# A change to a kernel

A Trainium2 kernel in raw Bass. Each change is traced through the code before it is run; then its result is given, and at the end why.

## The inputs

From the reference program:

~~~python
D_MODEL = 1024
BATCH = 1
SEQ = 512
DEPTH = 1
DEC_BATCH = 8
DEC_SEQ = 8
PAST_LEN = 256
PAGE_SIZE = 128
D_RNN = D_MODEL
LRU_BLOCKS = 16
LRU_BLOCK = D_RNN // LRU_BLOCKS
LRU_CONV = 4
LRU_C = 8.0
ATT_PATTERNS = ((128, 1), (512, 4), (2048, 16))
N_GROUPS = len(ATT_PATTERNS)
HEADS_PER_GROUP = 4
HEAD_DIM = 128
ATT_W = N_GROUPS * HEADS_PER_GROUP * HEAD_DIM
ATT_OUT = HEADS_PER_GROUP * HEAD_DIM
ATT_Q_BLOCK = 128
D_FF = 3 * D_MODEL
FFN_CONV = 3
N_IN = 2 * D_RNN + 3 * ATT_W + 2 * D_MODEL
IN_SPLITS = (D_RNN, 2 * D_RNN, 2 * D_RNN + ATT_W, 2 * D_RNN + 2 * ATT_W,
             2 * D_RNN + 3 * ATT_W, 2 * D_RNN + 3 * ATT_W + D_MODEL)
NORM_EPS = 1e-6
NEG_BIG = -1e30
kernel_name = 'hawk_dilated_swa_convffn_step'
~~~

The reference program's inputs, by name, type and shape:

~~~text
x_prompt: float32 [1, 512, 1024]
x_sample: float32 [8, 8, 1024]
state_lru_h: float32 [1, 8, 1024]
state_lru_conv: float32 [1, 8, 3, 1024]
cache_k_g0: float32 [1, 8, 128, 4, 128]
cache_v_g0: float32 [1, 8, 128, 4, 128]
cache_k_g1: float32 [1, 8, 256, 4, 128]
cache_v_g1: float32 [1, 8, 256, 4, 128]
cache_k_g2: float32 [1, 8, 256, 4, 128]
cache_v_g2: float32 [1, 8, 256, 4, 128]
state_ffn_conv: float32 [1, 8, 2, 6144]
norm1_g: float32 [1, 1024]
w_in: float32 [1, 1024, 8704]
conv_a_w: float32 [1, 4, 1024]
conv_a_b: float32 [1, 1024]
lru_wa: float32 [1, 16, 64, 64]
lru_ba: float32 [1, 1024]
lru_wx: float32 [1, 16, 64, 64]
lru_bx: float32 [1, 1024]
lru_lambda: float32 [1, 1024]
q_norm_g: float32 [1, 3, 128]
k_norm_g: float32 [1, 3, 128]
w_br_a: float32 [1, 1024, 1024]
w_br_b: float32 [1, 512, 1024]
w_out: float32 [1, 1024, 1024]
norm2_g: float32 [1, 1024]
w_up: float32 [1, 1024, 6144]
conv_f_w: float32 [1, 3, 6144]
conv_f_b: float32 [1, 6144]
w_down: float32 [1, 3072, 1024]
~~~

## The kernel

This version passes the check below. Parts that the changes do not touch are left out, as marked.

~~~python
from contextlib import ExitStack
import concourse.bass as bass
from concourse import mybir
F32 = mybir.dt.float32
F32R = mybir.dt.float32r
ALU = mybir.AluOpType
ACT = mybir.ActivationFunctionType
AX_X = mybir.AxisListType.X
P = 128
D = 1024
KT = D // P
SEQ = 512
NB, NT = 8, 8
NS = NB * NT
TOK = SEQ + NS
HALF = TOK // 2
PAST = 256
NG, NH, HD = 3, 4, 128
GW = NG * HD
AW = NG * NH * HD
DFF = 3 * D
FT = DFF // P
NCLS = 4
XA0, GA0, Q0, K0, V0, GTA0, GTB0 = 0, D, 2 * D, 2 * D + AW, 2 * D + 2 * AW, 2 * D + 3 * AW, 3 * D + 3 * AW
# ... lines 25 to 27 left out
C_ID, C_ONE, C_EPS, C_PM = 0, P, 2 * P, 2 * P + 1
C_SM = C_PM + 9 * P
C_N = C_SM + 4 * P + NG * NS
STRIP, SLOTS = 32, 2
DIA = SLOTS * P + NT * SLOTS
# ... lines 33 to 45 left out
NTL = 5
NSLOT = 3 * NTL
U_GA = 9 * NH
U_LRU = U_GA + KT
# ... lines 50 to 56 left out
def ring(u):
    return u % NSPL if u < U_GA else (u - U_GA) % 2
# ... lines 59 to 67 left out
def ffn_steps():
    for i in range(NPAIR):
        yield "up", i, 0
        for r in range(NRND):
# ... lines 72 to 82 stand in the diff
    w_br_a = t["w_br_a"][0].rearrange("(k p) n -> p k n", p=P)
    w_br_b = t["w_br_b"][0].rearrange("(k p) n -> p k n", p=P)
    w_out = t["w_out"][0].rearrange("(k p) n -> p k n", p=P)
    w_up = t["w_up"][0].rearrange("(k p) n -> p k n", p=P)
# ... lines 87 to 91 left out
    for hp in range(NH):
        for base in (K0, Q0, V0):
            for g in range(NG):
                units.append(cols(w_in, base + (g * NH + hp) * HD))
# ... lines 96 to 117 left out
    with ctx:
        def sem(name):
            return ctx.enter_context(nc.semaphore(name))
        def at(start, name, shape, dt=F32):
            return nc.alloc_sbuf_tensor_at(name, shape, dt, offset=start)
# ... lines 123 to 132 left out
        VEC = KT * TOK * 4
        ROW = TOK * 4
# ... lines 135 to 140 left out
        gq = at(o_small + 320, "gq", [P, NG])
        nrm = at(o_small + 352, "nrm", [P, 5, NTL * NG])
# ... lines 143 to 145 left out
        h = at(o_h, "h", [P, 2, KT, TOK], F32R)
        h_hi, h_lo = h[:, 0], h[:, 1]
        ident, ones = const[:, C_ID:C_ID + P], const[:, C_ONE:C_ONE + P]
# ... lines 149 to 151 left out
        a_qT = a_kT + NG * ROW
        a_sq = a_qT + NG * SEQ * 4
        a_gk = a_sq + GW * 4
        a_pr = a_gk + GW * 4
        a_pT = a_pr + 6 * P * 4
        a_di = a_pT + 6 * P * 4
        a_pn = a_di + 4 * DIA * 4
        a_vc = a_pn + GW * 4
        a_cT = a_vc + 16 * KB
        a_ob = a_cT + 8 * KB
# ... lines 162 to 168 stand in the diff
        q_tok = at(a_qt, "q_tok", [P, NTL, NG, HD])
        v_tok = at(a_vt, "v_tok", [P, NTL, NG, HD])
        NKC = 4
        kc = at(a_kc, "kc", [P, NKC, 4, HD])
        vc = at(a_vc, "vc", [P, NB, 4, HD])
        kcT = at(a_cT, "kcT", [P, NKC, 4 * P])
        kT = at(a_kT, "kT", [P, NG, TOK])
        qT = at(a_qT, "qT", [P, NG, SEQ])
        sq = at(a_sq, "sq", [P, GW])
        gkb = at(a_gk, "gkb", [P, GW])
# ... lines 179 to 185 stand in the diff
        att = at(a_at, "att", [P, NH, TOK])
        x_tok = at(a_vc, "x_tok", [P, NTL, D])
        x_sq = at(a_kT, "x_sq", [P, D])
        nat_v = at(a_kc, "nat_v", [V_N, D])
        g1_row = at(a_kc + 4 * KB, "g1_row", [1, D])
        gk_row = at(a_pr, "gk_row", [1, GW])
        nat_q = at(a_pT, "nat_q", [NG, HD])
        nat_f = at(a_vc, "nat_f", [F_N, 2 * DFF])
        sg_a = at(o_r, "sg_a", [P, KT, TOK])
# ... lines 195 to 198 left out
        att_hi = at(o_a, "att_hi", [P, NH, TOK], F32R)
        att_lo = at(o_a + NH * ROW, "att_lo", [P, NH, TOK], F32R)
        y_hi = at(o_a + VEC, "y_hi", [P, KT, TOK], F32R)
        y_lo = at(o_a + 2 * VEC, "y_lo", [P, KT, TOK], F32R)
        sg_b = at(o_a + 3 * VEC, "sg_b", [P, KT, TOK])
# ... lines 204 to 206 left out
        ga = at(l0 + 9632, "ga", [P, 2, TOK])
        l_y = at(l0 + 14240, "l_y", [P, TOK])
# ... lines 209 to 211 left out
        mg_lo = at(o_a, "mg_lo", [P, KT, TOK], F32R)
        mg_hi = at(l0, "mg_hi", [P, KT, TOK], F32R)
# ... lines 214 to 237 left out
        ps = [ctx.enter_context(nc.psum_tensor(f"ps{i}", [P, 1024], F32)) for i in range(4)]
        pu = [ps[1], ps[0]]
        acc = [p[:, :].rearrange("p (h n) -> p h n", h=2)[:, :, 0:HALF] for p in pu]
        TQ, SC, TRN = ps[1], ps[2], ps[3]
# ... lines 242 to 247 left out
        g_free, shift_rdy, smp_rdy, sq_rdy, ss_done = (sem(x) for x in ("g_free", "shift_rdy", "smp_rdy", "sq_rdy", "ss_done"))
# ... lines 249 to 254 left out
        tq_ps, tq_rdy, tqs_rdy = sem("tq_ps"), sem("tq_rdy"), sem("tqs_rdy")
        kv_out = [sem(f"kv_out{i}") for i in range(2 * NG)]
        s_zero = sem("s_zero")
        sc_ps, sc_read, mx_ready, p_ready, pT_ps, pT_ready = (sem(x) for x in ("sc_ps", "sc_read", "mx_ready", "p_ready", "pT_ps", "pT_ready"))
        o_ps, r_ready, o_ready, at_ps, at_ready = (sem(x) for x in ("o_ps", "r_ready", "o_ready", "at_ps", "at_ready"))
# ... lines 260 to 277 left out
        def diag(row):
            slots = row.rearrange("p (s n) -> p s n", n=P + NT)[:, :, 0:P]
            return slots.rearrange("p s (j n) -> p s j n", n=STRIP)[:, :, :, 0:NT]
        def strip(row, s, j):
            return row[:, s * P + j * STRIP:s * P + (j + 1) * STRIP]
        def strips(ap):
            used = ap.rearrange("p (j n) -> p j n", n=STRIP)[:, :, 0:SLOTS * NT]
            return used.rearrange("p j (s t) -> p s j t", t=NT)
        def by_batch(ap):
            return ap.rearrange("p (s j t) -> p s j t", s=SLOTS, t=NT)
# ... lines 288 to 297 left out
        def in_classes(b):
            return b.rearrange("p (i h r) -> p h r i", h=2, r=2)
        def group(b, w):
# ... lines 301 to 306 stand in the diff
            return TRN[:, 7 * P:8 * P]
        def key_bank(b):
            return TRN[:, 512 * (b % 2):512 * (b % 2) + 512]
        def seqs(ap, width):
            return ap.rearrange("p (b n) -> p b n", n=width)
        def done(eng, u):
            if u < U_GA:
                eng.wait_ge(tile_done, NTL * (u // 3 + 1))
            else:
                eng.wait_ge(unit_done, u - U_GA + 1)
        def freed(u):
            return (u - U_GA) // 2
# ... lines 319 to 322 left out
        def _(sp):
# ... lines 324 to 337 left out
            for r in range(2, NCLS):
                sp.dma_start(x_tok[:, r, :], x_rows[r]).then_inc(x_in[r], 16)
            sp.dma_start(x_tok[0:NS, NCLS, :], x_srows).then_inc(x_in[NCLS], 16)
# ... lines 341 to 346 left out
        def _(pool):
            for rows, name in ((slice(V_CW, V_CB), "conv_a_w"), (slice(V_CB, V_BA), "conv_a_b"),
                               (slice(V_BA, V_BX), "lru_ba"), (slice(V_BX, V_LAM), "lru_bx"),
                               (slice(V_LAM, V_N1), "lru_lambda"), (slice(V_N1, V_N2), "norm1_g"),
                               (slice(V_N2, V_SC), "norm2_g")):
                src = t[name]
# ... lines 353 to 358 stand in the diff
            pool.dma_start(nat_f[F_B:F_S, :], t["conv_f_b"]).then_inc(s_nat_f, 16)
            pool.dma_start(nat_f[F_S:F_N, :], t["state_ffn_conv"][0].rearrange("b s d -> (b s) d")).then_inc(s_nat_f, 16)
            def cached(dst, name, hp, b0, bn, s):
# ... lines 362 to 376 left out
            def store(hp, kv, g):
                buf = v_tok if kv else k_tok
                o_p, o_s = out[4 + 2 * g + kv][0, 0], out[13 + 2 * g + kv]
                s = kv_out[2 * g + kv]
                dst = o_p[:, hp, :].rearrange("(i r) d -> i r d", r=NCLS)
                pool.dma_start(dst, buf[P - SEQ // 16:P, 0:4, g, :] if g == 0 else buf[:, 0:4, g, :]).then_inc(s, 16)
                pool.dma_start(o_s[0, :, :, hp, :].rearrange("b t d -> (b t) d"), buf[0:NS, 4, g, :]).then_inc(s, 16)
# ... lines 384 to 389 left out
            for hp in range(NH):
# ... lines 391 to 399 left out
                pool.wait_ge(smp_rdy, 3 * hp + 3)
# ... lines 401 to 408 left out
            for buf, name in ((wa, "lru_wa"), (wx, "lru_wx")):
                src = t[name][0].rearrange("(c j) d e -> j d c e", j=2)
                for j in range(2):
                    pool.dma_start(buf[64 * j:64 * j + 64, :, 64 * j:64 * j + 64], src[j]).then_inc(gw_in, 16)
            pool.wait_ge(at_ready, 5 * NH)
# ... lines 414 to 417 left out
            for c in range(KT):
# ... lines 419 to 421 left out
                pool.tensor_tensor(a_2[:, :], a_a[:, :], a_a[:, :], ALU.mult).then_inc(a2_rdy, 1)
# ... lines 423 to 426 left out
            pool.dma_start(x_tok2[1][0:NS, 1, :], x_srows).then_inc(x2_in, 16)
# ... lines 428 to 440 left out
            for m in range(KT):
# ... lines 442 to 444 left out
                pool.dma_start(out[1].rearrange("b t d -> (b t) d")[:, m * P:(m + 1) * P],
                               y_tok[0:NS, 4, m * P:(m + 1) * P]).then_inc(y_out, 16)
# ... lines 447 to 452 left out
        def _(pe):
            mm, tr = pe.matmul, pe.transpose
            def row_tile(hp, s, between={}, weights={}):
                tl, B, r = hp * NSLOT + s, 3 * hp + s // NTL, s % NTL
# ... lines 457 to 460 left out
                if tl >= 2:
                    if (tl - 2) % NTL == NTL - 1:
                        pe.wait_ge(smp_rdy, (tl - 2) // NTL + 1)
                    else:
                        pe.wait_ge(g_free, rows_tiles(tl - 2))
                if tl < NTL:
                    pe.wait_ge(h_lo_rdy, tl + 2 if tl else 1)
# ... lines 468 to 483 left out
            def unit(u, x_hi, x_lo, ready=None, between={}):
                looped_unit(u, nkt[u], parts(u), freed(u), x_hi, x_lo, ready, between)
            def looped_unit(u, n, split, free, x_hi, x_lo, ready=None, between={}):
                w = w_s[:, ring(u), :, :, :]
                pe.wait_ge(lo_ready, split)
# ... lines 489 to 501 left out
            def x_to_features(r):
                if r >= 2:
                    pe.wait_ge(h_lo_rdy, r)
                bank = TRN if r % 2 else TQ
                rows = NS if r == NCLS else P
                for c in range(KT):
                    if c == 0 or (r == 0 and c == KT // 2):
                        pe.wait_ge(x_norm, r + 2 if r else 1 + 2 * c // KT)
                    last = tr(bank[:, c * rows:(c + 1) * rows], x_tok[0:rows, r, c * P:(c + 1) * P], ident[0:rows, 0:rows])
# ... lines 511 to 513 left out
            def warm(n):
                for _ in range(n):
                    mm(TRN[:, 512:512 + GW], sq[:, 0:P], sq[:, :], start=True, stop=True)
            def vector_rows():
                pe.wait_ge(s_nat, 16 * 9)
                for c in range(KT):
                    last = tr(TRN[:, c * V_N:(c + 1) * V_N], nat_v[:, c * P:(c + 1) * P], ident[0:V_N, 0:V_N])
                last.then_inc(vt_ps, 1)
            def ffn_vector_rows():
                pe.wait_ge(s_nat_f, 48)
                pe.wait_ge(vt_ready, 1)
                for a in range(2):
                    for c in range(FT):
                        last = tr(TRN[:, 512 * a + c * F_N:512 * a + (c + 1) * F_N],
                                  nat_f[:, (a * FT + c) * P:(a * FT + c + 1) * P], ident[0:F_N, 0:F_N])
                last.then_inc(vt_ps, 1)
# ... lines 530 to 543 stand in the diff
                if b == 0:
                    pe.wait_ge(vt_ready, 2)
                    if hp:
                        pe.wait_ge(at_ready, 5 * hp)
                if n >= 2:
                    pe.wait_ge(kcT_rdy[n % 2], n // 2)
                for i in range(4):
                    last = tr(key_bank(b)[:, i * P:(i + 1) * P], kc[:, n % NKC, i, :], ident)
                last.then_inc(kcT_ps, 1)
            def cached_scores(hp, s):
                n = hp * NB + 4 * s + 3
# ... lines 555 to 563 stand in the diff
                                  start=(s == 0 and g == 0), stop=(s == SLOTS - 1), skip_group_check=True)
# ... lines 565 to 573 stand in the diff
                pe.wait_ge(sc_read, e)
                if i == 1:
                    pe.wait_ge(tq_rdy, 6 * hp + 6)
                rows = slice(r * P, (r + 1) * P)
                mm(SC[:, 0:SEQ], qT[:, 0, rows], kT[:, 0, 0:SEQ], start=True, stop=True)
                mm(SC[:, SEQ:SEQ + P], qT[:, 1, rows], kT[:, 1, rows], start=True, stop=True)
                mm(SC[:, SEQ + P:SEQ + 2 * P], qT[:, 2, rows], kT[:, 2, rows], start=True, stop=True).then_inc(sc_ps, 1)
            def probs_T(hp, i):
                e = hp * 5 + i
# ... lines 583 to 589 stand in the diff
                else:
                    for n in range(4):
                        tr(TRN[:, n * P:(n + 1) * P], prob[:, n * P:(n + 1) * P], ident)
                    for g in range(NG):
                        last = tr(TRN[0:NS, 512 + g * P:512 + (g + 1) * P], prob[:, 512 + g * NS:512 + (g + 1) * NS], ident)
                last.then_inc(pT_ps, 1)
            def values(hp, i):
# ... lines 597 to 603 stand in the diff
                else:
# ... lines 605 to 611 stand in the diff
                    for s in range(SLOTS):
                        for n in range(4):
                            for j in range(4):
                                last = mm(o_bank()[j * STRIP:(j + 1) * STRIP, :], strip(dia[:, n, :], s, j),
                                          vc[:, 4 * s + j, n, :], start=False, stop=(s == SLOTS - 1 and n == 3),
                                          skip_group_check=True)
                last.then_inc(o_ps, 1)
            def out_T(hp, i):
                e = hp * 5 + i
# ... lines 621 to 626 stand in the diff
                 "A": cached_scores, "B": lambda hp, s: cached_scores(hp - 1, 1), "S": lambda hp, i: scores(hp - 1, i),
                 "P": lambda hp, i: probs_T(hp - 1, i), "V": lambda hp, i: values(hp - 1, i),
                 "O": lambda hp, i: out_T(hp - 1, i), "X": lambda hp, r: x_to_features(r),
                 "N": lambda hp, i: (vector_rows, ffn_vector_rows)[i]()}[step[0]](hp, int(step[1]))
# ... lines 631 to 634 left out
            for a in range(2):
                last = mm(SC[:, 512 * a:512 * a + 512], ones[0:1, :], g1_row[0:1, 512 * a:512 * a + 512], start=True, stop=True)
# ... lines 637 to 639 left out
            mm(gbank(1), ones[0:1, :], gk_row[0:1, :], start=True, stop=True)
            tr(ps[0][:, 512 + GW:512 + GW + NG], nat_q[:, :], ident[0:NG, 0:NG]).then_inc(row_ps, 1)
            warm(1)
            for hp in range(NH):
                for s in range(NSLOT):
                    steps = dict(OWN_PE.get(s, {}))
                    if hp:
                        steps.update(NEXT_PE.get(s, {}))
                    elif s in X_AT:
                        steps[X_AT[s]] = f"X{s + 1}"
                    elif s == 6:
                        steps[2] = "N0"
# ... lines 652 to 657 stand in the diff
                    pe.wait_ge(tqs_rdy, 2 * NH)
# ... lines 659 to 665 stand in the diff
                    pe.wait_ge(at_ready, 5 * NH)
                pe.wait_ge(xc_rdy, c + 1)
                if c:
                    pe.wait_ge(gate_read, c)
                for i, w in enumerate((wa, wx)):
                    for a in range(2):
                        last = mm(ps[2 + i][:, 512 * a:512 * a + LW // 2], w[:, c, :],
                                  xc[:, c % 2, a * LW // 2:(a + 1) * LW // 2], start=True, stop=True)
                last.then_inc(gate_ps, 1)
            for c in range(KT):
                unit(U_LRU + 3 * c, h_hi, h_lo)
                unit(U_LRU + 3 * c + 1, h_hi, h_lo)
                unit(U_LRU + 3 * c + 2, h_hi, h_lo, None, {1: lambda: gate_products(c)})
# ... lines 679 to 684 left out
            unit(U_BA, y_hi, y_lo)
            pe.wait_ge(gate_read, KT)
            pe.wait_ge(lst_rdy, KT)
            for c in range(KT):
                last = tr(ps[2][0:36, c * P:(c + 1) * P], l_st[:, c, :], ident)
            last.then_inc(lst_ps, 1)
            unit(U_BA + 1, y_hi, y_lo)
# ... lines 692 to 696 left out
            def x2_products(c):
                if c < KT:
# ... lines 699 to 704 left out
                    tr(ps[3][:, SEQ:TOK], x_tok2[1][0:NS, 1, c * P:(c + 1) * P], ident[0:NS, 0:NS]).then_inc(x2_ps, 1)
# ... lines 706 to 728 left out
            def y_rows(m):
# ... lines 730 to 736 left out
                tr(ps[3][0:NS, SEQ:SEQ + P], x2[:, m, SEQ:TOK], ident).then_inc(yt_ps, 1)
# ... lines 738 to 745 left out
            unit(up_unit(0), h_hi, h_lo, lambda k: (pe.wait_ge(xg2_hi, k + 1), pe.wait_ge(xg2_lo, k + 1)),
# ... lines 747 to 764 left out
        def _(act):
            A = act.activation
            def hi_split(u):
# ... lines 768 to 774 left out
                A(w_s[:, ring(u), 0, 0:nkt[u], :], w_raw[:, u % NRAW, 0:nkt[u], :], ACT.Copy).then_inc(hi_ready, 1)
            def hi_half(u, q):
                act.wait_ge((raw_in, raw_half)[q][u], 16)
                k = slice(4 * q, 4 * q + 4)
                A(w_s[:, u, 0, k, :], w_raw[:, u, k, :], ACT.Copy).then_inc(hi_ready, 1)
            def x_stat(r):
# ... lines 781 to 784 left out
                A(xst[0:rows, 1, r:r + 1], xst[0:rows, 0, r:r + 1], ACT.Sqrt, scale=1.0 / D, bias=eps[0:rows, :]).then_inc(x_root, 1)
            def x_hi(r):
                bank = TRN if r % 2 else TQ
                if r:
                    act.wait_ge(xT_ps, r + 2)
                if r == 0:
                    for q in range(2):
                        k = slice(4 * q, 4 * q + 4)
                        act.wait_ge(xT_ps, q + 1)
                        A(h_hi[:, k, CLS[0]:CLS[0] + P], group(bank[:, 512 * q:512 * q + 512], P), ACT.Copy).then_inc(h_hi_rdy, 1)
                elif r < NCLS:
                    A(h_hi[:, :, CLS[r]:CLS[r] + P], group(bank[:, :], P), ACT.Copy).then_inc(h_hi_rdy, 1)
                else:
                    x = group(bank[:, 0:KT * NS], NS)
                    for a in range(2):
                        A(h_hi[:, :, HALF * a + 2 * P:HALF * (a + 1)], x[:, :, NS // 2 * a:NS // 2 * (a + 1)], ACT.Copy)
                    A(hs[:, :, 0:NS], x, ACT.Copy).then_inc(h_hi_rdy, 1)
            def softplus():
                act.wait_ge(ln_fix, 2)
                A(sp4[:, 1, :], sp4[:, 0, :], ACT.Exp, scale=-1.0).then_inc(tab_link, 1)
                act.wait_ge(ln_fix, 3)
                A(sp4[:, 3, :], sp4[:, 2, :], ACT.Ln).then_inc(tab_link, 1)
            def take_rows(tl):
                hp, s = divmod(tl, NSLOT)
                B, r = s // NTL, s % NTL
                buf = (k_tok, q_tok, v_tok)[B]
                act.wait_ge(tile_done, tl + 1)
                if hp and r == 0 and B != 1:
# ... lines 813 to 819 stand in the diff
                    if m:
                        act.wait_ge(ss_done, m)
                    A(sq[:, :], gbank(tl), ACT.Square).then_inc(sq_rdy, 1)
                A(buf[:, r, :, :], group(gbank(tl), HD), ACT.Copy).then_inc(g_free, 1)
            def sample_stat(hp, B):
                buf, n = (k_tok, q_tok)[B], 3 * hp + B
                act.wait_ge(smp_rdy, n + 1)
                act.wait_ge(ss_done, 10 * hp + NTL * B + NCLS)
                A(group(sq[0:NS, :], HD), buf[0:NS, NCLS, :, :], ACT.Square).then_inc(sq_rdy, 1)
            def root_of(hp, B):
# ... lines 830 to 832 left out
                    act.wait_ge(scaled, 3 * n)
                A(nrm[:, 1, :], nrm[:, 0, :], ACT.Ln, scale=1.0 / HD, bias=eps).then_inc(ln_rdy, 1)
                act.wait_ge(ln_rdy, n + 1)
# ... lines 836 to 852 stand in the diff
                act.wait_ge(kcT_ps, n + 1)
                if n >= NKC:
                    act.wait_ge(kcT_used, n // NKC * NKC)
                A(kcT[:, b % NKC, :], key_bank(b), ACT.Copy).then_inc(kcT_rdy[n % 2], 1)
            def exps(hp, i):
                e = hp * 5 + i
                act.wait_ge(mx_ready, e + 1)
                pr = prob[:, 0:6 * P if i else 4 * P + NG * NS]
                A(pr, pr, ACT.Exp, bias=stat[:, e % 4, 2:3], accum_out=stat[:, e % 4, 3:4]).then_inc(p_ready, 1)
            def take_probs_T(hp, i):
# ... lines 863 to 866 left out
                if i:
                    A(probT[:, :], TRN[:, 0:6 * P], ACT.Copy).then_inc(pT_ready, 1)
                else:
# ... lines 870 to 876 stand in the diff
                if i:
                    A(att[:, hp, CLS[i - 1]:CLS[i - 1] + P], oT_bank(), ACT.Copy).then_inc(at_ready, 1)
                else:
                    A(sample(att[:, hp, :]), strips(oT_bank()), ACT.Copy).then_inc(at_ready, 1)
            def split_ahead(hp, s):
                if 1 <= s % NTL <= 3:
                    u = 3 * (3 * hp + s // NTL + 1) + s % NTL - 1
                    if u < U_GA + 2:
# ... lines 885 to 899 left out
            for hp in range(NH):
                for s in range(NSLOT):
                    tl = NSLOT * hp + s
                    prev = hp and s < 6
# ... lines 904 to 909 left out
                    if s == 13:
                        take_cached_T(hp, 1)
                    if tl:
# ... lines 913 to 930 stand in the diff
                    if s == 14:
                        for b in (3, 5, 7):
# ... lines 933 to 940 stand in the diff
            def att_hi_of(hp):
                A(att_hi[:, hp, :], att[:, hp, :], ACT.Copy).then_inc(at_hi_rdy, 1)
            for m in range(KT):
                if m == 0:
                    take_rows(NSLOT * NH - 1)
                else:
                    hi_split(U_GA + m + 1)
# ... lines 948 to 957 stand in the diff
                        act.wait_ge(s, 32 * NH)
                    for hp in range(NH):
                        att_hi_of(hp)
            def xa_rows(c):
# ... lines 962 to 966 left out
                for a in range(2):
                    A(in_classes(x[:, XPAD:XS0])[:, a], acc_prompt(acc[u % 2])[:, a], ACT.Copy)
                A(seqs(x[:, XS0:XW], XSEQ)[:, :, XPAD:XSEQ].rearrange("p (h b) t -> p h b t", h=2),
                  acc_sample(acc[u % 2]), ACT.Copy).then_inc(acc_free[u % 2], 1)
            def gates(c):
# ... lines 972 to 974 left out
                gate = lambda i, dst: A(dst[:, :].rearrange("p (h n) -> p h n", h=2),
                                        ps[2 + i][:, :].rearrange("p (h n) -> p h n", h=2)[:, :, 0:LW // 2], ACT.Tanh,
                                        scale=0.5, bias=sp4[:, 2 + i, c:c + 1])
# ... lines 978 to 980 left out
                A(a_a[:, :], g_r[:, :], ACT.Exp, scale=sp4[:, 1, c:c + 1], bias=sp4[:, 1, c:c + 1]).then_inc(aa_rdy, 1)
                A(a_s[:, :], g_r[:, :], ACT.Tanh, scale=sp4[:, 0, c:c + 1], bias=sp4[:, 0, c:c + 1]).then_inc(as_rdy, 1)
# ... lines 983 to 985 left out
            def y_part(c):
                act.wait_ge(y_rdy, c + 1)
                A(y_hi[:, c, :], l_y[:, :], ACT.Copy).then_inc(y_hi_rdy, 1)
# ... lines 989 to 1017 left out
            for m in range(KT):
# ... lines 1019 to 1022 left out
                if m:
                    act.wait_ge(mg_rdy, m)
                    A(mg_hi[:, m - 1, :], sg_b[:, m - 1, :], ACT.Copy).then_inc(mg_hi_rdy, 1)
                if m == 2:
                    act.wait_ge(lst_ps, 1)
                    A(l_row[:, :], ps[2][0:36, :], ACT.Copy).then_inc(lrow_rdy, 1)
            hi_split(U_OUT + 1)
            act.wait_ge(mg_rdy, KT)
            A(mg_hi[:, KT - 1, :], sg_b[:, KT - 1, :], ACT.Copy).then_inc(mg_hi_rdy, 1)
            A(ones_r[:, :], ones, ACT.Copy).then_inc(ones_rdy, 1)
            for c in range(KT):
# ... lines 1034 to 1036 left out
                A(xs[:, :], ps[3][:, 0:TOK], ACT.Copy).then_inc(x2_cp, 1)
                taken(act, U_OUT + c)
                A(h_hi[:, c, :], x2[:, c, :], ACT.Identity, scale=vt[:, c, V_N2:V_N2 + 1]).then_inc(xg2_hi, 1)
# ... lines 1040 to 1045 left out
                A(sq2_hi[:, c % 2, :], sq2[:, :], ACT.Copy).then_inc(sq2_hi_rdy, 1)
                hi_split(U_OUT + c + 2)
            act.wait_ge(sq2_used, KT)
            A(halves(root2[:, :]), NORM, ACT.Sqrt, scale=1.0 / D, bias=eps).then_inc(root2_rdy, 1)
# ... lines 1050 to 1052 left out
            def g_part(i):
# ... lines 1054 to 1057 left out
                A(g_hi[r % 2][:, i % PPR, :], gm[:, :], ACT.Copy).then_inc(g_hi_rdy, 1)
            def frows(r):
# ... lines 1060 to 1062 left out
                for q in range(4):
                    A(f_row[:, q, :], ps[2 + q // 2][0:18, 512 * (q % 2):512 * (q % 2) + 512], ACT.Copy).then_inc(frow_rdy, 1)
            def y_take(m):
                act.wait_ge(yt_ps, m + 1)
                A(y_tok[:, 0:4, m * P:(m + 1) * P], ps[3][:, 0:SEQ].rearrange("p (n d) -> p n d", n=4), ACT.Copy)
                A(y_tok[0:NS, 4, m * P:(m + 1) * P], ps[3][0:NS, SEQ:SEQ + P], ACT.Copy).then_inc(yt_rdy, 1)
# ... lines 1069 to 1082 left out
        def _(dve):
            STT, TT, TS = dve.scalar_tensor_tensor, dve.tensor_tensor, dve.tensor_scalar
# ... lines 1085 to 1090 left out
            def lo_half(u, q):
                dve.wait_ge(hi_ready, 3 * q + u + 1)
                k = slice(4 * q, 4 * q + 4)
                TT(w_s[:, u, 1, k, :], w_raw[:, u, k, :], w_s[:, u, 0, k, :], ALU.subtract).then_inc(lo_ready, 1)
            def x_scale(r):
# ... lines 1096 to 1101 left out
                for c in (slice(0, D // 2), slice(D // 2, D)) if r == 0 else (slice(0, D),):
                    STT(x_tok[0:rows, r, c], x_tok[0:rows, r, c], xst[0:rows, 2, r:r + 1], SC[0:rows, c],
                        ALU.mult, ALU.mult).then_inc(x_norm, 1)
            def x_lo(r):
# ... lines 1106 to 1108 left out
                if r == 0:
                    for q in range(2):
                        dve.wait_ge(h_hi_rdy, q + 1)
                        k, c = slice(4 * q, 4 * q + 4), slice(CLS[0], CLS[0] + P)
                        TT(h_lo[:, k, c], group(bank[:, 512 * q:512 * q + 512], P), h_hi[:, k, c], ALU.subtract).then_inc(h_lo_rdy, 1)
                elif r < NCLS:
                    c = slice(CLS[r], CLS[r] + P)
                    TT(h_lo[:, :, c], group(bank[:, :], P), h_hi[:, :, c], ALU.subtract).then_inc(h_lo_rdy, 1)
                else:
                    x = group(bank[:, 0:KT * NS], NS)
                    for a in range(2):
                        c = slice(HALF * a + 2 * P, HALF * (a + 1))
                        TT(h_lo[:, :, c], x[:, :, NS // 2 * a:NS // 2 * (a + 1)], h_hi[:, :, c], ALU.subtract)
                    TT(hs[:, :, NS:2 * NS], x, hs[:, :, 0:NS], ALU.subtract).then_inc(h_lo_rdy, 1)
            def gain_rows():
                dve.wait_ge(row_ps, 2)
                dve.tensor_copy(gkb[:, :], gbank(1))
                dve.tensor_copy(gq[:, :], ps[0][:, 512 + GW:512 + GW + NG]).then_inc(row_taken, 1)
            def softplus():
# ... lines 1128 to 1132 left out
                fixed(TS(sp4[:, 2, :], lam, -1.0, None, ALU.mult), 1)
                fixed(TT(sp4[:, 0, :], lam, sp4[:, 2, :], ALU.max), 2)
                dve.wait_ge(tab_link, 1)
                fixed(TS(sp4[:, 2, :], sp4[:, 1, :], 1.0, None, ALU.add), 3)
                fixed(dve.reciprocal(sp_t[:, 0, :], sp4[:, 2, :]), 4)
                fixed(TS(sp_t[:, 1, :], sp4[:, 2, :], -1.0, None, ALU.add), 5)
                fixed(TT(sp_t[:, 1, :], sp4[:, 1, :], sp_t[:, 1, :], ALU.subtract), 6)
                fixed(TT(sp_t[:, 1, :], sp_t[:, 1, :], sp_t[:, 0, :], ALU.mult), 7)
                dve.wait_ge(tab_link, 2)
                fixed(TT(sp_t[:, 1, :], sp_t[:, 1, :], sp4[:, 3, :], ALU.add), 8)
                fixed(TS(sp_t[:, 0, :], lam, -1.0, 0.0, ALU.mult, ALU.max), 9)
                fixed(TT(sp_t[:, 0, :], sp_t[:, 0, :], sp_t[:, 1, :], ALU.add), 10)
                TS(sp4[:, 0, :], sp_t[:, 0, :], 4.0, None, ALU.mult)
                TS(sp4[:, 1, :], sp_t[:, 0, :], -4.0, None, ALU.mult)
                TS(sp4[:, 2, :], vt[:, :, V_BA], 0.5, None, ALU.mult)
                TS(sp4[:, 3, :], vt[:, :, V_BX], 0.5, None, ALU.mult).then_inc(vt_ready, 1)
            def sample_rows(hp, B):
# ... lines 1150 to 1156 stand in the diff
                dve.wait_ge(sq_rdy, m + 1)
                dve.tensor_reduce(nrm[0:rows, 0, NG * r:NG * (r + 1)], group(sq[0:rows, :], HD), AX_X, ALU.add).then_inc(ss_done, 1)
            nlink = [0]
# ... lines 1160 to 1163 left out
            def sharpen(hp, B):
                n = 2 * hp + B
                dve.wait_ge(ss_done, NTL * (n + 1))
                nlinked(TS(nrm[:, 3, :], nrm[:, 0, :], 1.0 / HD, EPS, ALU.mult, ALU.add))
                dve.wait_ge(y0_rdy, n + 1)
                nlinked(TT(nrm[:, 4, :], nrm[:, 2, :], nrm[:, 2, :], ALU.mult))
                nlinked(TT(nrm[:, 4, :], nrm[:, 4, :], nrm[:, 3, :], ALU.mult))
                nlinked(TS(nrm[:, 4, :], nrm[:, 4, :], -0.5, 1.5, ALU.mult, ALU.add))
                nlinked(TT(nrm[:, 4, :], nrm[:, 4, :], nrm[:, 2, :], ALU.mult))
            def scale_rows(hp, B):
                buf, n = (k_tok, q_tok)[B], 2 * hp + B
                dve.wait_ge(g_free, rows_tiles(NSLOT * hp + NTL * B + NCLS - 1))
                dve.wait_ge(smp_rdy, 3 * hp + B + 1)
                for g in range(NG):
                    for r in range(NTL):
                        rows = NS if r == NCLS else P
                        x, s = buf[0:rows, r, g, :], nrm[0:rows, 4, NG * r + g:NG * r + g + 1]
                        if B:
                            last = TS(x, x, s, None, ALU.mult)
                        else:
                            last = STT(x, x, s, gkb[0:rows, HD * g:HD * (g + 1)], ALU.mult, ALU.mult)
                    last.then_inc(scaled, 1)
# ... lines 1186 to 1197 stand in the diff
                if n >= NKC:
                    dve.wait_ge(kcT_used, n // NKC * NKC)
                dve.tensor_copy(kcT[:, b % NKC, :], key_bank(b)).then_inc(kcT_rdy[n % 2], 1)
            def mask_max(hp, i):
# ... lines 1202 to 1207 left out
                if e >= 4:
                    dve.wait_ge(o_ready, e - 3)
# ... lines 1210 to 1212 left out
                else:
                    n0, n1, m0, m1 = 4 * P, NG * NS, C_SM, C_SM + 4 * P
                for w, (s0, n, m) in enumerate(((0, n0, m0), (512, n1, m1))):
                    last = dve.tensor_tensor_reduce(prob[:, s0:s0 + n], SC[:, s0:s0 + n],
                                                    masks[:, m - C_PM:m - C_PM + n], SCALE, -3e38, ALU.add, ALU.max,
                                                    st[:, w:w + 1])
                last.then_inc(sc_read, 1)
                dve.wait_ge(sc_read, e + 1)
                dve.tensor_reduce(st[:, 2:3], st[:, 0:2], AX_X, ALU.max, negate=True).then_inc(mx_ready, 1)
            def normed(hp, i):
# ... lines 1223 to 1230 left out
                TS(o_sb[:, e % 2, :], o_bank(), st[:, 4:5], None, ALU.mult).then_inc(o_ready, 1)
# ... lines 1232 to 1248 left out
            for hp in range(NH):
                for s in range(NSLOT):
                    B, r = divmod(s, NTL)
                    prev = hp and s < 6
# ... lines 1253 to 1258 left out
                    if s in (5, 10):
                        sample_rows(hp, B - 1)
                        row_sums(hp, B - 1, NCLS)
                        sharpen(hp, B - 1)
                        if not prev:
                            scale_rows(hp, B - 1)
                    elif s and r and s < 10:
                        row_sums(hp, B, r - 1)
                    if prev and s < 5:
# ... lines 1268 to 1274 stand in the diff
                        normed(hp - 1, s - 1)
                    if s == 5 and prev:
                        scale_rows(hp, 0)
                    if hp == 0 and s == 6:
                        dve.wait_ge(vt_ps, 1)
                        dve.tensor_copy(vt[:, :, :], TRN[:, 0:KT * V_N].rearrange("p (c n) -> p c n", c=KT)).then_inc(vt_ready, 1)
                    if hp == 0 and s == 9:
                        dve.wait_ge(vt_ps, 2)
                        dve.tensor_copy(ft[:, :, :].rearrange("p (h c) n -> p h (c n)", h=2),
                                        halves(TRN[:, :])[:, :, 0:FT * F_N]).then_inc(vt_ready, 1)
# ... lines 1285 to 1292 stand in the diff
                        for b in (4, 6):
                            take_cached_T(hp, b)
            for m in range(KT):
# ... lines 1296 to 1299 left out
                if m:
                    lo_split(U_GA + m + 1)
                if 1 <= m <= 5:
                    normed(NH - 1, m - 1)
                if m == 6:
                    for s in kv_out:
                        dve.wait_ge(s, 32 * NH)
                    for hp in range(NH):
                        dve.wait_ge(at_hi_rdy, hp + 1)
                        TT(att_lo[:, hp, :], att[:, hp, :], att_hi[:, hp, :], ALU.subtract).then_inc(at_lo_rdy, 1)
# ... lines 1310 to 1331 left out
            def multiplier(c):
# ... lines 1333 to 1336 left out
                STT(a_s[:, :], a_2[:, :], 1.0, a_s[:, :], ALU.add, ALU.mult).then_inc(m2_rdy, 1)
            def recur(c):
# ... lines 1339 to 1351 left out
                TT(sample(l_y[:, :]), hs_.rearrange("p (h b) t -> p h b t", h=2), sample(g_), ALU.mult).then_inc(y_rdy, 1)
# ... lines 1353 to 1357 left out
            def y_rest(c):
                dve.wait_ge(y_hi_rdy, c + 1)
                TT(y_lo[:, c, :], l_y[:, :], y_hi[:, c, :], ALU.subtract).then_inc(y_lo_rdy, 1)
# ... lines 1361 to 1371 left out
            def branch_b(m):
# ... lines 1373 to 1375 left out
                TT(halves(sg_b[:, m, :]), acc[u % 2], halves(sg_b[:, m, :]), ALU.mult).then_inc(acc_free[u % 2], 1)
            def branch_a(m):
# ... lines 1378 to 1380 left out
                TT(halves(sg_a[:, m, :]), acc[u % 2], halves(sg_a[:, m, :]), ALU.mult).then_inc(acc_free[u % 2], 1)
                taken(dve, u)
                taken(dve, U_BB + m)
                TT(sg_b[:, m, :], sg_a[:, m, :], sg_b[:, m, :], ALU.add).then_inc(mg_rdy, 1)
            def merged_lo(m):
                dve.wait_ge(mg_hi_rdy, m + 1)
                TT(mg_lo[:, m, :], sg_b[:, m, :], mg_hi[:, m, :], ALU.subtract).then_inc(mg_lo_rdy, 1)
# ... lines 1388 to 1407 left out
            for c in range(KT):
                u = U_OUT + c
                dve.wait_ge(unit_done, u - U_GA + 1)
# ... lines 1411 to 1413 left out
                TT(halves(x2[:, c, SEQ:TOK]), acc[u % 2][:, :, 2 * P:HALF], halves(xs[:, SEQ:TOK]), ALU.add).then_inc(acc_free[u % 2], 1)
                dve.wait_ge(xg2_hi, c + 1)
                taken(dve, u)
                STT(h_lo[:, c, :], x2[:, c, :], vt[:, c, V_N2:V_N2 + 1], h_hi[:, c, :], ALU.mult, ALU.subtract).then_inc(xg2_lo, 1)
                dve.wait_ge(sq2_hi_rdy, c + 1)
                TT(sq2_lo[:, c % 2, :], sq2[:, :], sq2_hi[:, c % 2, :], ALU.subtract).then_inc(sq2_lo_rdy, 1)
# ... lines 1420 to 1430 left out
            def ffn_conv(i, j):
# ... lines 1432 to 1440 left out
                TT(seqs(x[:, US0:UW], USEQ)[:, :, UPAD:USEQ], seqs(p_[:, 512 + SEQ - HALF:512 + HALF], NT),
                   seqs(rinv2[:, SEQ:TOK], NT), ALU.mult).then_inc(acc_free[u % 2], 1)
# ... lines 1443 to 1448 left out
                STT(y[:, :], x[:, 2:2 + CW], v[:, F_W + 2:F_W + 3], y[:, :], ALU.mult, ALU.add).then_inc(cv_rdy if j else cg_rdy, 1)
            def product(i):
# ... lines 1451 to 1457 left out
                TT(seqs(gm[:, SEQ:TOK], NT), ss(cg), ss(cv), ALU.mult).then_inc(gm_rdy, 1)
# ... lines 1459 to 1467 left out
                TT(g_lo[(i // PPR) % 2][:, i % PPR, :], gm[:, :], g_hi[(i // PPR) % 2][:, i % PPR, :], ALU.subtract).then_inc(g_lo_rdy, 1)
            for kind, i, m in ffn_steps():
# ... lines 1470 to 1473 left out
                else:
# ... lines 1475 to 1477 left out
                    TT(x2[:, m, :].rearrange("p (h n) -> p h n", h=2), acc[u % 2],
                       x2[:, m, :].rearrange("p (h n) -> p h n", h=2), ALU.add).then_inc(acc_free[u % 2], 1)
# ... lines 1480 to 1485 left out
    below, same, above = (d >= 0) & (d <= 31), (d >= 0) & (d <= 32), (d >= 1) & (d <= 32)
# ... lines 1487 to 1524 left out
~~~

## The check

Each version is built for the chip and then run in the instruction-level simulator with its race detector on. The run must end, and the outputs must be finite and agree with the reference within bounds. A version can fail by a data race, a semaphore race, a deadlock, NaN or inf, wrong values, a read of memory that it has not written, or a refusal by the build. The simulator fills memory that was never written with NaN and refuses most reads of bytes that still belong to an earlier tile. The race detector takes semaphore waits and drains, with what follows from them, as order. Queue order serves between TensorE's matmuls and transposes, except in the row-tile case below; on another engine it does not order a compute instruction's write after an earlier compute instruction's read, whatever the distance. It also counts as data races, when nothing orders them, two engines on one PSUM bank and 32-partition quadrant, reads included; two matmuls from different row tiles of one tiling mode into one bank and quadrant; and two Pool instructions in which different Q7 cores both read or both write the same 16 partitions, the cores being counted from each operand's start partition. A wait on an engine's compute instruction covers its earlier compute instructions. Most reads of SBUF or PSUM bytes last written under another tensor's name are refused, padding included.

## Change 1, to the kernel above

~~~diff
--- before.py
+++ after.py
@@ -72,11 +72,9 @@
             if i == min((r + 1) * PPR, NPAIR - 1):
                 for m in range(KT):
                     yield "down", r, m
-OWN_PE = {7: {1: "K0", 4: "K1", 7: "K2"},
-          12: {1: "Q0", 3: "T0", 5: "Q1", 7: "T1"}, 13: {1: "Q2", 3: "T2", 6: "T3"},
-          14: {0: "A0", 2: "T4", 3: "T5", 4: "T6", 5: "T7"}}
-NEXT_PE = {0: {1: "B0"}, 1: {0: "P0", 1: "S1", 4: "V0", 6: "O0"}, 2: {0: "P1", 1: "S2", 4: "V1", 6: "O1"},
-           3: {0: "P2", 1: "S3", 4: "V2", 6: "O2"}, 4: {0: "P3", 1: "S4", 4: "V3", 6: "O3"}, 5: {0: "P4", 4: "V4", 6: "O4"}}
+OWN_PE = {7: {1: "K0 K1 K2"}, 12: {1: "Q0 Q1 Q2", 5: "T0 T1"}, 13: {3: "T2 T3"}, 14: {0: "A0", 2: "T4 T5", 5: "T6 T7"}}
+NEXT_PE = {0: {1: "B0"}, 1: {0: "P0 S1", 4: "V0"}, 2: {0: "P1 S2 O0", 4: "V1"}, 3: {0: "P2 S3 O1", 4: "V2"},
+           4: {0: "P3 S4 O2", 4: "V3"}, 5: {0: "P4", 2: "O3", 4: "V4"}, 6: {0: "O4"}}
 X_AT = {0: 4, 1: 2, 2: 2, 3: 2}
 def build(nc, t):
     w_in = t["w_in"][0].rearrange("(k p) n -> p k n", p=P)
@@ -162,7 +160,8 @@
         a_mk = a_ob + KB
         a_hs = a_mk + (C_N - C_PM) * 4
         a_at = a_hs + KT * P * 4
-        a_end = a_at + NH * ROW
+        a_qb = a_at + NH * ROW
+        a_end = a_qb + NG * P * 4
         o_end = o_a + 107520
         assert a_end <= o_end <= 229344
         k_tok = at(a_kt, "k_tok", [P, NTL, NG, HD])
@@ -179,7 +178,8 @@
         prob = at(a_pr, "prob", [P, 6 * P])
         probT = at(a_pT, "probT", [P, 6 * P])
         dia = at(a_di, "dia", [P, 4, DIA])
-        p_new = at(a_pn, "p_new", [NS, GW])
+        qb = at(a_qb, "qb", [P, NG, P])
+        p_new = at(a_pn, "p_new", [P, GW])
         o_sb = at(a_ob, "o_sb", [P, 2, HD])
         masks = at(a_mk, "masks", [P, C_N - C_PM])
         hs = at(a_hs, "hs", [P, KT, P], F32R)
@@ -301,6 +301,10 @@
             return b.rearrange("p (g d) -> p g d", d=w)
         def gbank(tl):
             return ps[0][:, 512 * (tl % 2):512 * (tl % 2) + GW]
+        def feature_bank(g):
+            return TQ[:, 0:SEQ] if g == 0 else SC[:, 512 * (g - 1):512 * g]
+        def sample_features(g):
+            return TQ[:, SEQ + g * P:SEQ + g * P + NS]
         def o_bank():
             return TRN[:, 6 * P:7 * P]
         def oT_bank():
@@ -353,6 +357,10 @@
                 pool.dma_start(nat_v[rows, :], src[0] if len(src.shape) == 3 else src).then_inc(s_nat, 16)
             pool.dma_start(nat_v[V_SC:V_H0, :], t["state_lru_conv"][0].rearrange("b s d -> (b s) d")).then_inc(s_nat, 16)
             pool.dma_start(nat_v[V_H0:V_N, :], t["state_lru_h"][0]).then_inc(s_nat, 16)
+            for buf in (k_tok, q_tok, v_tok):
+                pool.memset(buf[:, NCLS, :, :], 0.0)
+            pool.memset(p_new[:, :], 0.0)
+            pool.memset(qb[:, :, :], 0.0)
             pool.memset(dia[:, :, :], 0.0).then_inc(s_zero, 1)
             pool.wait_ge(xT_ps, NTL + 1)
             pool.dma_start(nat_f[F_W:F_B, :], t["conv_f_w"][0]).then_inc(s_nat_f, 16)
@@ -530,14 +538,18 @@
             def to_features(hp, kv, g):
                 n = 6 * hp + NG * kv + g
                 pe.wait_ge(scaled, n + 1)
-                if n:
-                    pe.wait_ge(tq_rdy, n)
-                if g == 0 and n:
-                    pe.wait_ge(tqs_rdy, 2 * hp + kv)
+                if g == 0:
+                    if n:
+                        pe.wait_ge(tq_rdy, n)
+                        pe.wait_ge(tqs_rdy, 2 * hp + kv)
+                    else:
+                        pe.wait_ge(s_zero, 1)
+                    if hp and not kv:
+                        pe.wait_ge(sc_read, 5 * hp)
                 buf = q_tok if kv else k_tok
                 for r in range(NCLS):
-                    tr(TQ[:, r * P:(r + 1) * P], buf[:, r, g, :], ident)
-                tr(TQ[:, SEQ + g * NS:SEQ + (g + 1) * NS], buf[0:NS, NCLS, g, :], ident[0:NS, 0:NS]).then_inc(tq_ps, 1)
+                    tr(feature_bank(g)[:, r * P:(r + 1) * P], buf[:, r, g, :], ident)
+                tr(TQ[:, SEQ + g * P:SEQ + (g + 1) * P], buf[:, NCLS, g, :], ident).then_inc(tq_ps, 1)
             def cached_keys_T(hp, b):
                 n = hp * NB + b
                 pe.wait_ge(kc_in[n // 2 % 2], 80 * (n // NKC + 1))
@@ -555,9 +567,8 @@
                 for p in range(2):
                     pe.wait_ge(kcT_rdy[p], (n + 1) // 2)
                 if s == 0:
+                    pe.wait_ge(tq_rdy, 6 * hp + 6)
                     pe.wait_ge(tqs_rdy, 2 * hp + 2)
-                    if hp:
-                        pe.wait_ge(sc_read, 5 * hp)
                 for g, c0, cn in ((0, 0, P), (1, P, 2 * P), (2, 3 * P, P)):
                     for j in range(4):
                         last = mm(SC[j * STRIP:(j + 1) * STRIP, c0:c0 + cn], strip(dia[:, g, :], s, j), kcT[:, j, c0:c0 + cn],
@@ -565,9 +576,7 @@
                 last.then_inc(kcT_used, 4)
                 if s == SLOTS - 1:
                     for g in range(NG):
-                        for s_ in range(SLOTS):
-                            last = mm(SC[:, 512 + g * NS:512 + (g + 1) * NS], dia[:, g, s_ * P:(s_ + 1) * P], kT[:, g, SEQ:TOK],
-                                      start=(s_ == 0), stop=(s_ == SLOTS - 1))
+                        last = mm(SC[:, 512 + g * NS:512 + (g + 1) * NS], qb[:, g, :], kT[:, g, SEQ:TOK], start=True, stop=True)
                     last.then_inc(sc_ps, 1)
             def scores(hp, i):
                 e, r = hp * 5 + i, i - 1
@@ -583,7 +592,9 @@
                 pe.wait_ge(p_ready, e + 1)
                 if e:
                     pe.wait_ge(pT_ready, e)
-                    pe.wait_ge(at_ready, e)
+                    pe.wait_ge(o_ready, e)
+                if e >= 2:
+                    pe.wait_ge(at_ready, e - 1)
                 if i:
                     for n in range(6):
                         last = tr(TRN[:, n * P:(n + 1) * P], prob[:, n * P:(n + 1) * P], ident)
@@ -597,7 +608,7 @@
                 e, r = hp * 5 + i, i - 1
                 pe.wait_ge(pT_ready, e + 1)
                 if e:
-                    pe.wait_ge(o_ready, e)
+                    pe.wait_ge(at_ready, e)
                 if i:
                     srcs = [(probT[:, c * P:(c + 1) * P], v_tok[:, c, 0, :]) for c in range(4)]
                     srcs += [(probT[:, (3 + g) * P:(4 + g) * P], v_tok[:, r, g, :]) for g in (1, 2)]
@@ -605,7 +616,7 @@
                     pe.wait_ge(g_free, rows_tiles(NSLOT * hp + 13))
                     pe.wait_ge(smp_rdy, 3 * hp + 3)
                     pe.wait_ge(vc_in, 16 * (3 + NB) * (hp + 1))
-                    srcs = [(p_new[:, g * P:(g + 1) * P], v_tok[0:NS, NCLS, g, :]) for g in range(NG)]
+                    srcs = [(p_new[:, g * P:(g + 1) * P], v_tok[:, NCLS, g, :]) for g in range(NG)]
                 for n, (p_, v_) in enumerate(srcs):
                     last = mm(o_bank(), p_, v_, start=(n == 0), stop=(n == len(srcs) - 1), skip_group_check=(i == 0))
                 if i == 0:
@@ -621,6 +632,8 @@
                 pe.wait_ge(o_ready, e + 1)
                 if e:
                     pe.wait_ge(at_ready, e)
+                if i < 4:
+                    pe.wait_ge(pT_ready, e + 2)
                 tr(oT_bank(), o_sb[:, e % 2, :], ident).then_inc(at_ps, 1)
             def attend(hp, step):
                 {"K": lambda hp, g: to_features(hp, 0, g), "Q": lambda hp, g: to_features(hp, 1, g), "T": cached_keys_T,
@@ -652,6 +665,9 @@
                     elif s == 9:
                         steps[2] = "N1"
                     row_tile(hp, s, steps, {0: 3, 4: 6} if hp == s == 0 else {})
+            def steps_of(names):
+                for step in names.split():
+                    attend(NH, step)
             for m in range(KT):
                 if m == 0:
                     pe.wait_ge(tq_rdy, 6 * NH)
@@ -659,7 +675,7 @@
                 if m == 1:
                     pe.wait_ge(g_free, rows_tiles(NSLOT * NH - 1))
                     pe.wait_ge(smp_rdy, 3 * NH)
-                unit(U_GA + m, h_hi, h_lo, None, {k: (lambda step=step: attend(NH, step)) for k, step in NEXT_PE.get(m, {}).items()})
+                unit(U_GA + m, h_hi, h_lo, None, {k: (lambda names=names: steps_of(names)) for k, names in NEXT_PE.get(m, {}).items()})
             def gate_products(c):
                 if c == 0:
                     pe.wait_ge(gw_in, 64)
@@ -813,7 +829,9 @@
                     for g in range(NG):
                         act.wait_ge(kv_out[2 * g + B // 2], 32 * hp)
                 if r == NCLS:
-                    A(p_new[:, :], gbank(tl)[NS:2 * NS, :], ACT.Copy).then_inc(shift_rdy, 1)
+                    if tl == NCLS:
+                        act.wait_ge(s_zero, 1)
+                    A(p_new[0:NS, :], gbank(tl)[NS:2 * NS, :], ACT.Copy).then_inc(shift_rdy, 1)
                     return
                 if B < 2:
                     m = 10 * hp + s
@@ -836,17 +854,17 @@
                 A(nrm[:, 2, :], nrm[:, 1, :], ACT.Exp, scale=-0.5).then_inc(y0_rdy, 1)
             def key_features(hp, g):
                 act.wait_ge(tq_ps, 6 * hp + g + 1)
-                A(kT[:, g, 0:SEQ], TQ[:, 0:SEQ], ACT.Copy).then_inc(tq_rdy, 1)
+                A(kT[:, g, 0:SEQ], feature_bank(g), ACT.Copy).then_inc(tq_rdy, 1)
             def query_features(hp, g):
                 act.wait_ge(tq_ps, 6 * hp + NG + g + 1)
-                A(qT[:, g, :], TQ[:, 0:SEQ], ACT.Identity, scale=gq[:, g:g + 1]).then_inc(tq_rdy, 1)
+                A(qT[:, g, :], feature_bank(g), ACT.Identity, scale=gq[:, g:g + 1]).then_inc(tq_rdy, 1)
             def query_strips(hp):
                 act.wait_ge(tq_ps, 6 * hp + 6)
                 if hp == 0:
                     act.wait_ge(s_zero, 1)
                 for g in range(NG):
-                    last = A(diag(dia[:, g, :]), by_batch(TQ[:, SEQ + g * NS:SEQ + (g + 1) * NS]), ACT.Identity,
-                             scale=gq[:, g:g + 1])
+                    A(diag(dia[:, g, :]), by_batch(sample_features(g)), ACT.Identity, scale=gq[:, g:g + 1])
+                    last = A(strips(qb[:, g, :]), by_batch(sample_features(g)), ACT.Identity, scale=gq[:, g:g + 1])
                 last.then_inc(tqs_rdy, 1)
             def take_cached_T(hp, b):
                 n = hp * NB + b
@@ -870,7 +888,7 @@
                     act.wait_ge(smp_rdy, 3 * hp + 3)
                     for n in range(4):
                         A(diag(dia[:, n, :]), strips(TRN[:, n * P:(n + 1) * P]), ACT.Copy)
-                    A(p_new[:, :], TRN[0:NS, 512:512 + GW], ACT.Copy).then_inc(pT_ready, 1)
+                    A(p_new[0:NS, :], TRN[0:NS, 512:512 + GW], ACT.Copy).then_inc(pT_ready, 1)
             def take_out(hp, i):
                 e = hp * 5 + i
                 act.wait_ge(at_ps, e + 1)
@@ -913,18 +931,20 @@
                         take_rows(tl - 1)
                     if prev and s:
                         take_probs_T(hp - 1, s - 1)
+                    if hp and s == 6:
+                        take_out(hp - 1, 4)
                     if s in (5, 10):
                         sample_stat(hp, s // 10)
                         root_of(hp, s // 10)
                     if s == 7:
                         key_features(hp, 0)
-                    if s == 8:
                         key_features(hp, 2)
                     if s == 12:
                         query_features(hp, 0)
-                    if s == 13:
                         query_features(hp, 2)
                         query_strips(hp)
+                    if prev and s >= 2:
+                        take_out(hp - 1, s - 2)
                     split_ahead(hp, s)
                     if hp == 0 and s == 11:
                         softplus()
@@ -933,8 +953,6 @@
                             take_cached_T(hp, b)
                     if prev and s < 5:
                         exps(hp - 1, s)
-                    if prev and s:
-                        take_out(hp - 1, s - 1)
             def gate_raw(u, dst):
                 done(act, u)
                 A(halves(dst), acc[u % 2], ACT.Copy).then_inc(acc_free[u % 2], 1)
@@ -948,10 +966,10 @@
                     gate_raw(U_GA + m - 1, sg_a[:, m - 1, :])
                 if 1 <= m <= 5:
                     take_probs_T(NH - 1, m - 1)
+                if 2 <= m <= 6:
+                    take_out(NH - 1, m - 2)
                 if m < 5:
                     exps(NH - 1, m)
-                if 1 <= m <= 5:
-                    take_out(NH - 1, m - 1)
                 if m == 6:
                     act.wait_ge(at_ready, 5 * NH)
                     for s in kv_out:
@@ -1150,7 +1168,7 @@
                 n, tl = 3 * hp + B, NSLOT * hp + NTL * B + NCLS
                 buf = (k_tok, q_tok, v_tok)[B]
                 dve.wait_ge(shift_rdy, n + 1)
-                TT(buf[0:NS, NCLS, :, :], group(gbank(tl)[0:NS, :], HD), group(p_new[:, :], HD), ALU.add).then_inc(smp_rdy, 1)
+                TT(buf[0:NS, NCLS, :, :], group(gbank(tl)[0:NS, :], HD), group(p_new[0:NS, :], HD), ALU.add).then_inc(smp_rdy, 1)
             def row_sums(hp, B, r):
                 m = 10 * hp + NTL * B + r
                 rows = NS if r == NCLS else P
@@ -1186,12 +1204,12 @@
             def middle_features(hp, kv):
                 dve.wait_ge(tq_ps, 6 * hp + NG * kv + 2)
                 if kv:
-                    TS(qT[:, 1, :], TQ[:, 0:SEQ], gq[:, 1:2], None, ALU.mult).then_inc(tq_rdy, 1)
+                    TS(qT[:, 1, :], feature_bank(1), gq[:, 1:2], None, ALU.mult).then_inc(tq_rdy, 1)
                 else:
-                    dve.tensor_copy(kT[:, 1, 0:SEQ], TQ[:, 0:SEQ]).then_inc(tq_rdy, 1)
+                    dve.tensor_copy(kT[:, 1, 0:SEQ], feature_bank(1)).then_inc(tq_rdy, 1)
             def sample_keys(hp):
                 dve.wait_ge(tq_ps, 6 * hp + NG)
-                dve.tensor_copy(kT[:, :, SEQ:TOK], group(TQ[:, SEQ:SEQ + NG * NS], NS)).then_inc(tqs_rdy, 1)
+                dve.tensor_copy(kT[:, :, SEQ:TOK], group(TQ[:, SEQ:SEQ + NG * P], P)[:, :, 0:NS]).then_inc(tqs_rdy, 1)
             def take_cached_T(hp, b):
                 n = hp * NB + b
                 dve.wait_ge(kcT_ps, n + 1)
@@ -1268,7 +1286,6 @@
                         mask_max(hp - 1, s)
                     if s == 7:
                         middle_features(hp, 0)
-                    if s == 8:
                         sample_keys(hp)
                     split_ahead(hp, s)
                     if prev and s:
@@ -1285,8 +1302,8 @@
                     if hp == 0 and s == 11:
                         softplus()
                     if s == 12:
+                        middle_features(hp, 1)
                         take_cached_T(hp, 0)
-                        middle_features(hp, 1)
                     if s == 13:
                         take_cached_T(hp, 2)
                     if s == 14:
~~~

### Trace

1. Hunks in order.
- Step tables: several names per string; O_i now comes one tile after V_i, and O4 sits at s=6.
- Addresses: `a_qb`, 1536 B more. `qb` is new; `p_new` becomes [P, GW].
- `feature_bank`: TQ bank 0, SC bank 0, SC bank 1. `sample_features`: TQ bank 1, pitch 128.
- Pool memsets of slot 4 of k/q/v_tok, `p_new`, `qb`, before `s_zero`.
- `to_features`: waits only at g=0, full 128-row transposes.
- `cached_scores`: waits, and one matmul from `qb`.
- `probs_T`, `values`, `out_T`: waits on o_ready, at_ready, pT_ready.
- `steps_of` for the tail; ACT `take_rows`, features, `query_strips`, `p_new[0:NS]`.
- ACT loops: `take_out` moves later. DVE: `sample_rows`, `middle_features`, `sample_keys`, order at s=7 and s=12.

2. Space. With k/q/v_tok (3×7680), kc 8192, kT 6912 stacked from o_a: a_qT 38144, a_sq 44288, a_gk 45824, a_pr 47360, a_pT 50432, a_di 53504, a_pn 57856, a_ob = 57856+1536+... needs care with the printed order: a_pn, then a_vc 59392, a_cT 75776, a_ob 83968, a_mk 84992, a_hs 92416 (1856×4=7424), a_at 96512, a_qb 105728, a_end 107264. The limit is 107520, so 256 B remain. The first offsets stand in left-out lines. `p_new` already had GW*4 bytes reserved, so its growth in partitions moves nothing.

3. Who zeros rows 64..127? `pool.memset(buf[:, NCLS, :, :], 0.0)`, all on full partitions, so each Q7 core keeps its own 16. `s_zero` is on the last memset, and by the check it covers the earlier ones. Later writers touch only `[0:NS]`. ACT's first `p_new[0:NS, :]` write waits `s_zero` at tl=4; DVE's `sample_rows` follows through shift_rdy. PE waits `s_zero` at n=0, before its first read of these rows. `query_strips` waits it at hp=0 before `qb`. Nothing printed lies over slot 4, `p_new` or `qb` at that time. Closed by `act.wait_ge(s_zero, 1)` and `pe.wait_ge(s_zero, 1)`.

4. Is `qb` the same operand as the two `dia` slices? `diag` puts sample (s,j,t) at s*136+j*32+t; slice s_ starts at s*128, so its row is j*32+8s+t. `strips(qb)` puts (s,j,t) at j*32+8s+t. The two old matmuls summed disjoint rows; one matmul gives the same sums, and unused rows are zero. Shapes [P,2,4,8] match on both sides. WAR on `qb` at hp=1: B0 of hp=0 read it at s=0; ACT rewrites after tq_ps≥12, which covers earlier PE work. Values agree.

5. K and Q banks. K0 writes TQ banks 0 and 1, K1 SC bank 0 and TQ bank 1, K2 SC bank 1 and TQ bank 1. ACT reads TQ bank 0 after tq_ps 1, DVE SC bank 0 after 2, ACT SC bank 1 and DVE TQ bank 1 after 3. At no moment does PE write a bank being read: K1 and K2 avoid TQ bank 0, and K2 avoids SC bank 0. Queries have the same shape, with ACT on TQ bank 1 after tq_ps 6hp+6.
Reuse: Q0 waits tq_rdy≥6hp+3 and tqs_rdy≥2hp+1, totals that only all takes reach, since later increments need Q transposes. K0 of hp=1 waits tq_rdy≥6, tqs_rdy≥2, sc_read≥5. At hp=3 the values are 18, 6, 15. At hp=0, SC held the g1 rows read by DVE `x_scale`; `scaled`≥1 comes from DVE later in its queue, and a wait covers earlier instructions. Transposes occupy 512+3*128=896 columns of TQ, in bounds.

6. A0 lost `sc_read`. Does SC get overwritten early? K0 of the same hp already waited 5*hp, and A0 waits tq_rdy≥6hp+6 and tqs_rdy≥2hp+2, so every feature read of SC is over. Has-written bits left by transposes are cleared by `start=(s == 0 and g == 0)` on each quadrant; B0 continues with no SC writer between. In SC bank 1, each `qb` group is started and stopped before the next. Closed.

7. TRN bank 1 holds probs columns 512..767, o_bank and oT_bank. PE order is P_e, S, O_{e-1}, V_e (P4, O3, V4, then O4).
- P_e waits pT_ready e, o_ready e, at_ready e-1: the DVE read of o_{e-1} and ACT read of oT_{e-2} are finished.
- O_{e-1} waits o_ready e, at_ready e-1, and pT_ready e+1: ACT has left P_e.
- V_e waits pT_ready e+1 and at_ready e: take_out(e-1) is done before o_bank is written.
- O4 has no pT wait, but V4 had waited for the last pT_ready.
`o_sb[:, e % 2]`: normed(e) follows V_e's o_ps, and O_{e-2} preceded it on PE. No bank pair is left open.

8. Deadlock? Trip s=2, hp=1: PE runs P1, S2, O0. P1 needs exps(1) from ACT s=1 and normed(0) from DVE s=1. O0 needs pT_ready of P1; ACT at s=2 runs `take_probs_T(0,1)` before `take_out(0,0)`. V1 needs at_ready 1, met there.
Trip s=5: ACT does take_probs_T(4), sample_stat, root_of, then take_out(3). DVE `sample_rows`, `row_sums` and `sharpen` stand before normed(4), and none needs V4. V4 waits at_ready 4, then normed(4) runs.
s=6: O4 at k=0; ACT takes it after `take_rows(tl-1)`, whose tile PE finished. Five take_outs, 0..3 at s=2..5 and 4 at s=6.
Tail: m=2..6 gives take_out 0..4; at m=6 it stands before `act.wait_ge(at_ready, 5 * NH)`. O4 at m=6 needs normed(4) of m=5. `gate_raw` of m-1 needs only unit m-1, whose V got its at_ready from ACT m-1. No cycle.

9. T steps. T0/T1 at s=12 follow Q2; DVE does `middle_features(hp, 1)` before `take_cached_T(hp, 0)`, matching the new PE order. T3 waits kcT_rdy[1]≥4hp+1, from ACT's take(1) at s=13. A0 waits both counters ≥4hp+2; take(3) at ACT s=14 needs only T3. T5..T7 need takes 3..5, whose kcT_used comes from A0. T0 waits at_ready 5hp, met by O4 at s=6. P0 of the next trip comes after B0, which waited the last kcT takes.

10. WAR on `p_new`: V0 read it at s=1; ACT's next shift at s=5 follows at_ps of O0. Full K=128 with zero rows on both operands of V0 adds exact zeros. `sample_keys` takes `[:, :, 0:NS]` of pitch 128, shape [P,3,64], same as its destination.

11. Does `row_tile` split "K0 K1 K2"? `attend` uses `step[0]`, `int(step[1])`, so an unsplit string would run K0 alone and ACT would wait for tq_ps 3 for ever. The calling loop is in left-out lines 468 to 483, which the diff does not touch. Only the tail's caller is printed, and it splits through `steps_of`. The printed lines do not decide this.

12. Weighing. No printed line yields a fault. The riskiest new access is O_{e-1} into TRN bank 1 beside ACT's probability read, closed by `pe.wait_ge(pT_ready, e + 2)`. What remains is the unseen splitting in `row_tile`, which would hang, and the 256 B margin. The forecast is that the version passes.

Verdict before the run: it passes the check (chance of passing: 82 in 100).

### Result

The version passed the check. It also gave the right result on a Trainium2 chip.

## Why change 1 passed

A near version failed with a data race:

~~~text
RaceCondition: Serialization hazard (Pool instruction with Q7 core 0 writing SBUF partitions 64-79 then Pool instruction with Q7 core 4 writing SBUF partitions 64-79): the earlier instruction is Pool instruction #17 and engine Pool is only synchronized with Pool instructions through #4 when the current instruction issues; two Q7 cores both reading, or both writing, the same 16 SBUF partitions at the same time can corrupt data and hang the Pool engine (seen on trn2 hardware). Make the Pool engine wait for the earlier instruction's completion before it issues the current one.
Earlier instruction:
[cut]
~~~

From that version to this one:

~~~diff
--- before.py
+++ after.py
@@ -359,6 +359,6 @@
             pool.dma_start(nat_v[V_H0:V_N, :], t["state_lru_h"][0]).then_inc(s_nat, 16)
             for buf in (k_tok, q_tok, v_tok):
-                pool.memset(buf[NS:P, NCLS, :, :], 0.0)
-            pool.memset(p_new[NS:P, :], 0.0)
+                pool.memset(buf[:, NCLS, :, :], 0.0)
+            pool.memset(p_new[:, :], 0.0)
             pool.memset(qb[:, :, :], 0.0)
             pool.memset(dia[:, :, :], 0.0).then_inc(s_zero, 1)
~~~

The easiest place to break is the run of new Pool memsets before `s_zero`. Nothing makes Pool wait between them, and all but the last carry no increment.

They are safe because every operand starts at partition 0: `pool.memset(buf[:, NCLS, :, :], 0.0)`, `pool.memset(p_new[:, :], 0.0)`, then `qb` and `dia` in full. Core k then writes partitions 16k to 16k+15 in each of them, so no two cores write the same 16.

The near version cleared only the padding rows, `buf[NS:P, NCLS, :, :]` and `p_new[NS:P, :]`, starting at partition 64. Counted from there, core 0 writes 64-79. In a following memset that starts at 0, core 4 writes 64-79, which is the pair of cores in the message. The earlier instruction is likely the `p_new` memset and the later one the `qb` memset; the message does not name the tensors. It reports Pool synchronized only through #4 while the earlier instruction is #17.

The deciding rule, cores counted from the operand's start partition, comes from the check's statement and the message. Clearing the full range costs nothing in correctness: the rows 0 to 63 are written later, behind `s_zero`, by `A(p_new[0:NS, :], ...)` and by `sample_rows` through `shift_rdy`.

The trace in hindsight. Step 3 decided it: "all on full partitions, so each Q7 core keeps its own 16" is the property that the near version lacked.

Step 1 is false in "waits only at g=0": `pe.wait_ge(scaled, n + 1)` still stands at every g, and only the waits for reuse of the banks, with the one on `s_zero`, are confined to g=0.

Step 7 is false in "TRN bank 1 holds probs columns 512..767": at i=0 the transposes fill 512..895 on rows 0 to 63, over `o_bank()` at 768..895. `pe.wait_ge(o_ready, e)` and V's wait on `pT_ready` still order this.

Step 9 is false in "take(3) at ACT s=14 needs only T3": for hp≥1, n = 8hp+3 is at least `NKC`, so it also waits `kcT_used` for 8hp, already supplied by that time by the previous A0 and B0. For the same reason "takes 3..5, whose kcT_used comes from A0" holds for takes 4 and 5 only.

The pass settles step 11's doubt about `row_tile` splitting the strings, and shows that the space of step 2, whose first offsets rested on left-out lines, fits; it does not confirm the exact total.

To carry over. When a change adds back-to-back Pool compute instructions with no wait between them, compare the start partitions of their operands: a padding-only memset from partition 64 beside a full one puts two Q7 cores on the same 16 partitions.
